# A change to a kernel

A Trainium2 kernel in raw Bass. Each change is traced through the code before it is run; then its result is given, and at the end why.

## The inputs

From the reference program:

~~~python
D_MODEL = 1024
BATCH = 1
SEQ = 256
DEPTH = 2
DEC_BATCH = 1
DEC_SEQ = 512
PAST_LEN = 128
N_MEM = 256
HY_WIDTH = 512
HY_CONV = 3
HY_EMB = 33
HY_BANDS = (HY_EMB - 1) // 2
HY_ORDER = 64
HY_DECAY_TARGET = 1e-2
HY_FAST_PCT = 0.3
HY_SLOW_PCT = 1.5
SSM_WIDTH = 512
SSM_HEAD_DIM = 64
SSM_HEADS = SSM_WIDTH // SSM_HEAD_DIM
SSM_GROUPS = 2
SSM_STATE = 128
SSM_CONV = 5
SSM_CHUNK = 128
BC_WIDTH = SSM_GROUPS * SSM_STATE
XBC_WIDTH = SSM_WIDTH + 2 * BC_WIDTH
MIX_WIDTH = HY_WIDTH + SSM_WIDTH
IN_WIDTH = 3 * HY_WIDTH + SSM_WIDTH + XBC_WIDTH + 2 * SSM_HEADS
XA_HEADS = 4
XA_HEAD_DIM = D_MODEL // XA_HEADS
D_FF = 4 * D_MODEL
EPS = 1e-5
kernel_name = "hyena_ssd_parallel_encoder"
f32 = jnp.float32
~~~

The reference program's inputs, by name, type and shape:

~~~text
x_prompt: float32 [1, 256, 1024]
x_sample: float32 [1, 512, 1024]
mem_prompt: float32 [1, 256, 1024]
mem_sample: float32 [1, 256, 1024]
norm_mix: float32 [2, 1024]
w_in: float32 [2, 1024, 3088]
hy_conv_w: float32 [2, 3, 1536]
hy_conv_b: float32 [2, 1536]
hy_fw1: float32 [2, 33, 64]
hy_fb1: float32 [2, 64]
hy_fw2: float32 [2, 64, 64]
hy_fb2: float32 [2, 64]
hy_fw3: float32 [2, 64, 1024]
hy_fb3: float32 [2, 1024]
hy_sin_freq: float32 [2, 64]
hy_bias: float32 [2, 512]
hy_norm: float32 [2, 512]
ssm_conv_w: float32 [2, 5, 1024]
ssm_conv_b: float32 [2, 1024]
ssm_dt_bias: float32 [2, 2, 8]
ssm_A_log: float32 [2, 2, 8]
ssm_D: float32 [2, 8]
ssm_norm: float32 [2, 512]
w_out: float32 [2, 1024, 1024]
norm_xattn: float32 [2, 1024]
norm_mem: float32 [2, 1024]
w_q: float32 [2, 1024, 1024]
w_kv: float32 [2, 1024, 2048]
w_o: float32 [2, 1024, 1024]
norm_mlp: float32 [2, 1024]
w_up: float32 [2, 1024, 4096]
w_down: float32 [2, 4096, 1024]
norm_final: float32 [1024]
~~~

## The kernel

This version passes the check below. Parts that the changes do not touch are left out, as marked.

~~~python
from contextlib import ExitStack
import numpy as np
import concourse.bass as bass
from concourse import mybir
F32 = mybir.dt.float32
F32R = mybir.dt.float32r
ALU = mybir.AluOpType
ACT = mybir.ActivationFunctionType
AX = mybir.AxisListType
P = 128
DEPTH = 2
D = 1024
KT = D // P
LP, LS = 256, 512
T = LP + LS
TT = T // P
NMEM = 256
M2 = 2 * NMEM
HY = 512
SSM = 512
HEADS = 8
GROUPS = 2
# ... lines 23 to 25 left out
EPS = 1e-5
# ... lines 27 to 29 left out
C_IN, C_GATE, C_OUT, C_V0, C_K, C_V1, C_Q, C_O, C_MLP = 0, 20, 24, 32, 36, 44, 48, 56, 64
CH = C_MLP + 16 * QUARTERS
AHEAD = 2
T_IN, T_OUT, T_K, T_Q, T_O, T_MLP = 0, 20, 28, 36, 44, 52
TILES = T_MLP + 64
N_FEAT, N_WIN, N_FWD, N_INV = 0, 1, 4, 10
DFT = N_INV + 3
# ... lines 37 to 54 left out
for _ in range(3):
    _m, _e = np.frexp(_rest)
    _part = float(np.ldexp(np.round(_m * 2 ** 9) / 2 ** 9, _e)) if len(PI_PARTS) < 2 else float(np.float32(_rest))
# ... lines 58 to 64 stand in the diff
    def link(self, ins):
        ins.then_inc(self.sem, 1)
        self.n += 1
        self.eng.wait_ge(self.sem, self.base + self.n)
def build_trunk(nc, xT, memT, wstream, dft, fw3, params, consts, yT):
    ctx = ExitStack()
    with ctx:
        def sem(name):
            return ctx.enter_context(nc.semaphore(name))
        BASE = 16512
        TB = 4 * KT * T
        oX, oA, oB = BASE, BASE + TB, BASE + 3 * TB
        oRAW = BASE + 5 * TB
        oHI = oRAW + AHEAD * 4096
        oLO = oHI + 2 * 4096
        at = [oLO + 2 * 4096]
        def place(name, shape, off, dt=F32):
            return nc.alloc_sbuf_tensor_at(name, shape, dt, offset=off)
# ... lines 83 to 90 left out
        A_hi, A_lo = place("A_hi", [P, KT, T], oA, F32R), place("A_lo", [P, KT, T], oA + TB, F32R)
        B_hi, B_lo = place("B_hi", [P, KT, T], oB, F32R), place("B_lo", [P, KT, T], oB + TB, F32R)
        raw = place("raw", [P, AHEAD, D], oRAW)
        whi, wlo = place("whi", [P, 2, D], oHI, F32R), place("wlo", [P, 2, D], oLO, F32R)
# ... lines 95 to 97 left out
        rbc = small("rbc", [P, T])
        acc = small("acc", [P, T + 6])
        sq = small("sq", [P, T + 6])
        rmem_bc = small("rmem_bc", [P, M2])
        stat = small("stat", [P, 4, 8])
        rcol, rmem = small("rcol", [P, 8]), small("rmem", [P, 4])
# ... lines 104 to 106 left out
        oE = at[0]
        oRING = oE + 24576 + 4 * 3104
        assert oRING + 8192 <= 229344, oE
        zf = place("zf", [P, 4, T], oB)
        x0f = place("x0f", [P, 4, T], oB + 12288)
        ysum = place("ysum", [P, TT, SSM], oB + 24576)
# ... lines 113 to 115 left out
        gate = place("gate", [P, TT, SSM], oB + 36864)
        bcf = place("bcf", [P, 4, T], oE)
        pad = [place(f"pad{i}", [P, 774], oE + 24576 + 3104 * i) for i in range(2)]
        tap = [place(f"tap{i}", [P, 774], oE + 24576 + 6208 + 3104 * i) for i in range(2)]
        ztok = place("ztok", [P, TT, HY], oE + 24576)
        ring = place("ring", [P, 2, D], oRING)
# ... lines 122 to 124 left out
        ident_r = place("ident_r", [P, P], oRING + 6144, F32R)
        mask_r = place("mask_r", [P, 2, P], oRING + 6656, F32R)
        group_r = place("group_r", [P, 12], oRING + 7680, F32R)
# ... lines 128 to 142 stand in the diff
        dtw = place("dtw", [P, 4, 96], oB + 3072)
        dte = dtw[:, 1, :]
        m_hi, m_lo = place("m_hi", [P, KT, M2], oE, F32R), place("m_lo", [P, KT, M2], oE + 16384, F32R)
# ... lines 146 to 159 left out
        q_prompt = place("q_prompt", [P, 4, LP // 2], oA + 16384)
        itab = place("itab", [P, 3, D], oB)
# ... lines 162 to 165 left out
        G = [ctx.enter_context(nc.psum_tensor(f"G{i}", [P, 1024], F32)) for i in range(2)]
        M = [ctx.enter_context(nc.psum_tensor(f"M{i}", [P, 1024], F32)) for i in range(2)]
        MB = [M[0][:, 0:512], M[0][:, 512:1024], M[1][:, 0:512], M[1][:, 512:1024]]
        GB = [G[0][:, 0:512], G[0][:, 512:1024], G[1][:, 0:512], G[1][:, 512:1024]]
# ... lines 170 to 175 left out
        ident = c_("ident")
# ... lines 177 to 179 left out
        raw_in = [sem(f"raw_in{i}") for i in range(AHEAD)]
        ring_in = [sem(f"ring_in{i}") for i in range(2)]
        mem_in = [sem(f"mem_in{i}") for i in range(2)]
        fw3_in, out_done = sem("fw3_in"), sem("out_done")
        hi_done, neg_done, chunk_used = sem("hi_done"), sem("neg_done"), sem("chunk_used")
        half_used = sem("half_used")
        lo_in = [[sem(f"lo_in{s}_{h}") for h in range(2)] for s in range(2)]
        psum_free = sem("psum_free")
# ... lines 188 to 193 left out
        pre_sq = sem("pre_square")
# ... lines 195 to 201 stand in the diff
        q_cp, itab_in = sem("odd_part_copied"), sem("inverse_tables_in")
        dt_abs, dt_ex = sem("dt_abs"), sem("dt_exp")
        z_t, z_c = sem("z_turned"), sem("z_copied")
        fw_mm, k_cp, nyq, bank_f = sem("forward_dft"), sem("k_copied"), sem("nyquist_copied"), sem("spectrum_done")
        nyq_mm, alt_r = sem("nyquist"), sem("tiles_summed")
        inv_mm, yh_r, yh_s, yh_a = sem("inverse_dft"), sem("hyena_y"), sem("hyena_square"), sem("hyena_acc")
        yh_n, yh_hi, y_rdy = sem("hyena_scaled"), sem("hyena_hi"), sem("mixer_ready")
        x_t, x_c = sem("xs_turned"), sem("xs_copied")
        cum_in, cum_mm, cum_c, cum_e = sem("dA_ready"), sem("cum_product"), sem("cum_copied"), sem("cum_exp")
# ... lines 211 to 218 stand in the diff
        v_ev = sem("v_evacuated")
# ... lines 220 to 226 left out
        def gate_bank(t):
            return GB[t] if t < 4 else MB[t - 2]
# ... lines 229 to 231 left out
        STARTS = (0, 1, 6, 7)
# ... lines 233 to 247 stand in the diff
            sp.dma_start(cst[:, :], consts).then_inc(s_cst, 16)
            for i in range(4):
                if i < AHEAD:
                    sp.dma_start(raw[:, i, :], wstream[i]).then_inc(raw_in[i], 16)
# ... lines 252 to 254 left out
            def chunks(L, first, number):
                with sp.Fori(0, number // AHEAD) as i:
                    for s in range(AHEAD):
                        c = L * CH + i * AHEAD + (first + s)
                        sp.wait_ge(hi_done, c * 2 + 2)
# ... lines 260 to 285 stand in the diff
                    sp.dma_start(raw[:, k % AHEAD, :], wstream[c + AHEAD]).then_inc(raw_in[k % AHEAD], 16)
                    if k < 2:
                        sp.wait_ge(y_rdy, L * 8 + 4)
                    else:
                        sp.wait_ge(m_lod, L * KT + k - 1)
# ... lines 291 to 307 left out
        def _(act):
# ... lines 309 to 315 left out
            def high_part(L, c):
                s = (c + 2) % AHEAD
                act.wait_ge(raw_in[s], L * (CH // AHEAD * 16) + 16 * ((c + 2) // AHEAD + 1))
                split(s, L * CH + c)
# ... lines 320 to 340 left out
            with act.Fori(0, DEPTH) as L:
# ... lines 342 to 344 left out
                for j in range(20):
# ... lines 346 to 374 left out
                    if j >= 8:
# ... lines 376 to 379 left out
                        act.activation(cbs[:, n % 2, :], MB[0][:, 0:P], ACT.Copy).then_inc(cb_c, 1)
                        t, g = n // 2, n % 2
                        for d in range(2):
                            for h in range(4):
# ... lines 384 to 457 stand in the diff
                    for j in range(4):
                        act.wait_ge(yh_r, L * 8 + (n + j + 1))
                        act.activation(yh_sq[j][:, a:b], yf[:, j, a:b], ACT.Square).then_inc(yh_s, 1)
# ... lines 461 to 556 left out
        def diag(pe, L, n):
            t, g = n // 2, n % 2
            pe.wait_ge(ssd_w, L * 12 + n + 1)
            if n >= 1:
                pe.wait_ge(ssd_yf, L * 12 + n)
            for h in range(4):
                c0 = (4 * g + h) * 64
                last = pe.matmul(MB[1][:, h * 64:(h + 1) * 64], wmat[n % 2][:, h, :], xtok[:, t, c0:c0 + 64],
                                 start=True, stop=True)
            last.then_inc(ssd_y, 1)
# ... lines 567 to 577 left out
        def _(pe):
            mm, turn = pe.matmul, pe.transpose
            def three(out, a_hi, a_lo, b_hi, b_lo, start, stop):
                mm(out, a_hi, b_hi, start=start, stop=False)
                mm(out, a_hi, b_lo, start=False, stop=False)
                return mm(out, a_lo, b_hi, start=False, stop=stop)
            def half_in(c, s, h):
                pe.wait_ge(hi_done, c * 2 + (h + 1))
                pe.wait_ge(lo_in[s][h], c * 8 + (16 - 8 * s))
# ... lines 587 to 618 left out
            with pe.Fori(0, DEPTH) as L:
# ... lines 620 to 682 left out
                for n in range(TT * GROUPS):
                    project(8 + n, None, (lambda: diag(pe, L, n - 2)) if n >= 2 else (lambda: blocks(pe, L, 0)) if n else None)
                    if n == 0:
# ... lines 686 to 746 stand in the diff
                        pe.wait_ge(h_up, L * 8 + s)
                        if s >= 2:
                            pe.wait_ge(off_f, L * 8 + (s - 1))
# ... lines 750 to 753 left out
                    if s < NS:
                        pe.wait_ge(xw_r, L * 8 + (s + 1))
                        if s == 0:
                            pe.wait_ge(x_c, L * 9 + 9)
                        for g in range(GROUPS):
# ... lines 759 to 764 stand in the diff
                        last = mm(GB[b][0:1, :], c_("alt", 0, 1), total[:, 0:HY], start=True, stop=True)
                    last.then_inc(nyq_mm, 1)
# ... lines 767 to 783 stand in the diff
                        pe.wait_ge(nyq, L * 2 + 2)
                    for part in range(2):
                        tiles = Z_TILES[j][part]
                        for i, t in enumerate(tiles):
                            o = (part * len(tiles) + i) * P
# ... lines 789 to 823 stand in the diff
                            sine = part == 0 if i < 2 else part == 1
                            last = mm(INV_SAMPLE[jj][:, part * 256:(part + 1) * 256],
                                      spec[:, i, int(sine), jj * P:(jj + 1) * P], tab[:, part * 256:(part + 1) * 256],
# ... lines 827 to 862 stand in the diff
                stat_bcast(L * NORMS + 2, rcol)
# ... lines 864 to 868 left out
                def values(h):
                    for i in range(4):
                        c = (C_V0, C_V1)[h] + i
                        for kk in range(2):
# ... lines 873 to 876 left out
                            for t in range(4):
                                tk = slice(t * P, (t + 1) * P)
# ... lines 879 to 957 left out
        def _(dve):
# ... lines 959 to 1013 left out
            with dve.Fori(0, DEPTH) as L:
# ... lines 1015 to 1154 left out
                take(11)
# ... lines 1156 to 1179 stand in the diff
                    d, t, _ = STEPS[s]
                    dve.wait_ge(st_mm, L * 8 + (s + 1))
                    h = hst[:, d, :]
                    if s not in STARTS:
                        link(tt(heads(h), heads(h), over(dec[:, d, t, :], HEADS, 64), ALU.mult))
                        tt(h, h, S_BANK, ALU.add).then_inc(h_up, 1)
                        dve.wait_ge(h_up, L * 8 + (s + 1))
                def take_off(s):
                    d, _, t = STEPS[s]
# ... lines 1189 to 1216 stand in the diff
                    dve.wait_ge(fw_mm, L * 6 + (j + 1))
                    dve.wait_ge(k_cp, L * 12 + (2 * j + 2))
                    if tile in (2, 4):
                        link(dve.memset(im[0:1, :], 0.0))
                    link(tt(w, bk[0], re, ALU.mult))
                    if tile in (2, 4):
                        r = 32 * (tile // 2 - 1)
                        link(dve.tensor_copy(re[0:1, :], acc[r:r + 1, 0:HY]))
                    link(tt(v, bk[1], re, ALU.mult))
                    link(tt(re, bk[1], im, ALU.mult))
                    link(tt(re, w, re, ALU.subtract))
# ... lines 1228 to 1259 stand in the diff
                        z = yf[:, j, a:b]
                        dve.wait_ge(q_cp, L * 8 + ((j // 2 + 1) * 2 if n == 0 else n + j + 1))
                        link(tt(z[:, 0:half], banks[j][:, 0:half], odd[:, j, :], ALU.add))
                        link(tt(z[:, 2 * half - 1:half - 1:-1], banks[j][:, 0:half], odd[:, j, :], ALU.subtract))
                        tt(z, z, x0f[:, j, a:b], ALU.mult).then_inc(yh_r, 1)
                        if n and j >= 2:
                            hyena_sum(a, b, n, j - 1)
                def hyena_sum(a, b, n, j):
                    dve.wait_ge(yh_s, L * 8 + (n + j + 1))
                    ins = tt(acc[:, a:b], yh_sq[0][:, a:b] if j == 1 else acc[:, a:b], yh_sq[j][:, a:b], ALU.add)
                    if j < 3:
# ... lines 1271 to 1282 stand in the diff
                hyena_sum(LP, T, 4, 3)
                variance(L * NORMS + 2, TT, 1.0 / HY)
# ... lines 1285 to 1446 left out
    chunks = np.zeros((DFT, P, D), np.float32)
# ... lines 1448 to 1450 left out
    for length, t0 in ((LP, 0), (LS, 2)):
# ... lines 1452 to 1457 left out
        chunks[N_FEAT, 65, start] = 1
# ... lines 1459 to 1461 left out
        win = np.exp(-t * deltas)
# ... lines 1463 to 1468 left out
        nt, half = length // P, length // 2
# ... lines 1470 to 1533 left out
~~~

## The check

Each version is built for the chip and then run in the instruction-level simulator with its race detector on. The run must end, and the outputs must be finite and agree with the reference within bounds. A version can fail by a data race, a semaphore race, a deadlock, NaN or inf, wrong values, a read of memory that it has not written, or a refusal by the build. The simulator fills memory that was never written with NaN and refuses most reads of bytes that still belong to an earlier tile.

## Change 1, to the kernel above

~~~diff
--- before.py
+++ after.py
@@ -58,7 +58,7 @@
     PI_PARTS.append(_part)
     _rest -= _part
 ROUND = 1.5 * 2 ** 23
-V_LAYER = 294
+V_LAYER = 286
 class Chain:
     def __init__(self, eng, sem):
         self.eng, self.sem, self.base, self.n = eng, sem, 0, 0
@@ -128,15 +128,15 @@
         ncum = place("ncum", [P, 2, TT, HEADS], oRING + 7744)
         hpm = place("hpm", [P, TT, 2, HY], oA)
         spec = place("spec", [P, 6, 2, HY], oA + 24576)
-        fw3s = place("fw3s", [P, D], oA + 24576 + 16384)
-        fw3d = place("fw3d", [P, 2, HY], oA + 24576 + 20480)
+        win = place("win", [P, 3, D], oA + 24576)
+        fw3_fwd, fw3_bwd = rbc[0:66, 0:HY], sq[0:66, 256:256 + HY]
+        fw3_sum, fw3_dif = rmem_bc[0:66, 0:HY], rbc[0:66, 0:HY]
         xtok = place("xtok", [P, TT, SSM], oE + 12288)
-        btok = place("btok", [P, TT, GROUPS, P], oE)
-        hst = place("hst", [P, 2, SSM], oHI)
-        xw = [place(f"xw{i}", [P, SSM], oHI + 4096 + 2048 * i) for i in range(2)]
-        tmp = place("tmp", [P, SSM], oLO)
-        junk = place("junk", [P, SSM], oLO + 2048)
-        ysf = place("ysf", [P, 4, T], oE + 24576)
+        btok = place("btok", [P, TT, GROUPS, P], oRING)
+        hst = place("hst", [P, 2, SSM], oE + 24576)
+        xw = [place(f"xw{i}", [P, SSM], oE + 24576 + 4096 + 2048 * i) for i in range(2)]
+        tmp = place("tmp", [P, SSM], oRING + 6144)
+        ysf = place("ysf", [P, 4, T], oE + 12288)
         yh_sq = [sq, place("yh_sq1", [P, T], oA + 7 * 3072), place("yh_sq2", [P, T], oA + 6 * 3072), rbc]
         dtf = place("dtf", [P, T], oB)
         cbs = sq[:, 0:256].rearrange("p (a b) -> p a b", a=2)
@@ -195,7 +195,7 @@
         wdt_h, wdt_l, dt_mm = sem("wdt_hi_done"), sem("wdt_lo_done"), sem("dt_taken")
         dt_p, dt_f, dt_t = sem("dt_product"), sem("dt_scaled"), sem("dt_turned")
         conv_x, silu_d = sem("conv_for_silu"), sem("silu_done")
-        gate_ev, gate_raw = sem("gate_evacuated"), sem("gate_copied")
+        gate_mm, gate_ev, win_in = sem("gate_product"), sem("gate_evacuated"), sem("windows_in")
         f_mm, f_arg, f_sin = sem("filter_product"), sem("filter_arg"), sem("filter_sin")
         f_h, z_rdy, fw3_r = sem("filter_ready"), sem("z_ready"), sem("fw3_split")
         fk_mm, fold_h, fold_z = sem("filter_dft"), sem("filters_folded"), sem("z_folded")
@@ -211,8 +211,8 @@
         tab_r, cum_t, cum_hi, wide_r = sem("rounded_tables"), sem("cum_turned"), sem("cum_hi"), sem("cum_spread")
         ssd_mm, cb_c, ssd_e, ssd_w, ssd_y = (sem(n) for n in (
             "ssd_products", "cb_copied", "ssd_exp", "ssd_weights", "ssd_diag"))
-        ssd_yf, xw_r, st_mm, h_up, off_mm, off_f = (sem(n) for n in (
-            "ssd_diag_taken", "xw_ready", "state_product", "state_updated", "off_product", "off_taken"))
+        ssd_yf, xw_r, st_mm, h_up, off_mm, off_f, off_add = (sem(n) for n in (
+            "ssd_diag_taken", "xw_ready", "state_product", "state_updated", "off_product", "off_taken", "off_added"))
         yg_r, yg_s, ys_v, ys_q, ys_r, ys_n, ys_t, ys_c, ys_hi = (sem(n) for n in (
             "gated_ready", "gated_square", "ssm_var", "ssm_std", "ssm_rcol", "ssm_scaled", "ssm_turned", "ssm_copied", "ssm_hi"))
         m_hid, m_lod = sem("mem_hi_done"), sem("mem_lo_done")
@@ -233,15 +233,16 @@
         NS = len(STEPS)
         TILE_ORDER = (0, 1, 4, 5, 2, 3)
         Z_TILES = (((3, 5), (2, 4)), ((3, 5), (2, 4)), ((0,), (1,)), ((1,), (0,)), ((2,), (5,)), ((4,), (3,)))
-        K_BANKS, S_BANK, O_BANK = (MB[0], MB[1]), MB[2], MB[3]
+        K_BANKS, S_BANK, O_BANK = ((MB[0], MB[1]), (MB[2], MB[3])), MB[0], MB[1]
         Z_BANKS = ((GB[0], GB[1]), (GB[2], GB[3]))
         INV_SAMPLE = MB
-        INV_PROMPT = [GB[2 + j // 2][:, (j % 2) * 256:(j % 2) * 256 + 256] for j in range(4)]
+        INV_PROMPT = [GB[j // 2][:, (j % 2) * 256:(j % 2) * 256 + 256] for j in range(4)]
         Y_BANKS = (GB[0], GB[1])
-        B_BANKS = (MB[2], MB[3], MB[0])
+        B_BANKS = (MB[0], MB[1], MB[0])
         def ring_value(L, n):
-            per_layer = 16 * (N_INV // 2)
-            return L * per_layer + 16 * (n // 2 + 1)
+            if n == N_FEAT:
+                return L * 64 + 16
+            return L * (64 if n % 2 == 0 else 48) + 16 * ((n - N_FWD) // 2 + (2 if n % 2 == 0 else 1))
         block = ctx.enter_context(nc.Block())
         @block.sync
         def _(sp):
@@ -260,26 +261,32 @@
                         sp.dma_start(raw[:, s, :], wstream[c + AHEAD]).then_inc(raw_in[s], 16)
             with sp.Fori(0, DEPTH) as L:
                 sp.dma_start(ring[0:33, 0, 0:T], dft[N_FEAT][0:33, 0:T]).then_inc(ring_in[0], 16)
-                chunks(L, 0, C_OUT)
-                for n in range(1, N_INV):
-                    if n == 6:
+                chunks(L, 0, C_GATE + 2)
+                sp.wait_ge(psum_free, L * TILES + 20 + 2)
+                sp.dma_start(fw3_fwd, fw3[L][0:66, 0:HY]).then_inc(fw3_in, 16)
+                sp.dma_start(fw3_bwd, fw3[L][0:66, HY:D]).then_inc(fw3_in, 16)
+                sp.dma_start(acc[64:66, 0:T], dft[N_FEAT][64:66, 0:T]).then_inc(fw3_in, 16)
+                for k in range(2):
+                    c = L * CH + C_GATE + 2 + k
+                    if k == 1:
+                        sp.wait_ge(chunk_used, L * CH + (C_GATE + 2))
+                        for n in range(3):
+                            sp.dma_start(win[:, n, :], dft[N_WIN + n]).then_inc(win_in, 16)
+                    sp.wait_ge(hi_done, c * 2 + 2)
+                    sp.dma_start(raw[:, k, :], wstream[c + AHEAD]).then_inc(raw_in[k], 16)
+                for n in range(N_FWD, N_INV):
+                    u = n - 2
+                    if n == N_FWD:
+                        sp.wait_ge(off_add, L * 8 + 8)
+                    elif u in (N_FWD, N_FWD + 1, N_FWD + 3):
+                        sp.wait_ge(fk_mm, L * 12 + (2, 4, None, 8)[u - N_FWD])
+                    elif u == N_FWD + 2:
+                        sp.wait_ge(fw_mm, L * 6 + 2)
+                    sp.dma_start(ring[:, n % 2, :], dft[n]).then_inc(ring_in[n % 2], 16)
+                    if n == N_FWD + 3:
                         sp.wait_ge(z_t, L * TT + TT)
                         for i in range(3):
                             sp.dma_start(itab[:, i, :], dft[N_INV + i]).then_inc(itab_in, 16)
-                    if n == 1:
-                        sp.wait_ge(chunk_used, L * CH + (C_GATE + 4))
-                        sp.dma_start(fw3s[0:66, :], fw3[L][0:66, :]).then_inc(fw3_in, 16)
-                        sp.dma_start(acc[64:66, 0:T], dft[N_FEAT][64:66, 0:T]).then_inc(fw3_in, 16)
-                    u = n - 2
-                    if u == N_FEAT:
-                        sp.wait_ge(f_mm, L * 8 + 1)
-                    elif N_WIN <= u < N_FWD:
-                        sp.wait_ge(f_h, L * TT + 2 * (u - N_WIN + 1))
-                    elif u in (N_FWD, N_FWD + 1, N_FWD + 3, N_FWD + 4):
-                        sp.wait_ge(fk_mm, L * 12 + (2, 4, None, 8, 10)[u - N_FWD])
-                    elif u == N_FWD + 2:
-                        sp.wait_ge(fw_mm, L * 6 + 2)
-                    sp.dma_start(ring[:, n % 2, :], dft[n]).then_inc(ring_in[n % 2], 16)
                 for k in range(KT):
                     c = L * CH + C_OUT + k
                     sp.wait_ge(hi_done, c * 2 + 2)
@@ -384,74 +391,89 @@
                                 ins = act.activation(expd[2 * (n % 2) + d][:, h, :], MB[2 + d][:, h * P:(h + 1) * P], ACT.Exp,
                                                      bias=ncum[:, d, t, 4 * g + h:4 * g + h + 1])
                             ins.then_inc(ssd_e, 1)
-                def copy_z(t):
-                    act.wait_ge(z_t, L * TT + t + 1)
-                    act.activation(ztok[:, t, :], MB[t % 2], ACT.Copy).then_inc(z_c, 1)
-                act.preload_act_table(ACT.Silu)
-                for j in range(2):
-                    high_part(L, C_GATE + j)
-                for t in range(4):
-                    copy_z(t)
-                act.wait_ge(chunk_used, L * CH + (C_GATE + 4))
-                act.wait_ge(ssd_y, L * 12 + 12)
-                for t in (4, 5, 0, 1):
-                    act.activation(gate[:, t, :], gate_bank(t), ACT.Silu,
-                                   scale=rcol[:, t:t + 1]).then_inc(gate_ev, 1)
-                    if t == 5:
-                        copy_z(4)
-                        copy_z(5)
-                act.wait_ge(gate_raw, L * 2 + 2)
-                for t in (2, 3):
-                    act.activation(gate[:, t, :], gate[:, t, :], ACT.Silu).then_inc(gate_ev, 1)
-                act.wait_ge(x_t, L * 9 + 9)
-                for i in range(3):
+                def copy_b(i):
+                    act.wait_ge(x_t, L * 9 + (7 + i))
                     act.activation(btok[:, 2 * i:2 * i + 2, :, :], B_BANKS[i].rearrange("p (t g n) -> p t g n", t=2, g=2),
                                    ACT.Copy).then_inc(x_c, 1)
                 def first_state(s):
                     act.wait_ge(st_mm, L * 8 + (s + 1))
                     act.activation(hst[:, STEPS[s][0], :], S_BANK, ACT.Copy).then_inc(h_up, 1)
-                for j in range(6):
-                    for part in range(2):
-                        act.wait_ge(fk_mm, L * 12 + (2 * j + part + 1))
-                        act.activation(spec[:, TILE_ORDER[j], part, :], K_BANKS[part], ACT.Copy).then_inc(k_cp, 1)
-                        if j == 0:
-                            first_state(part)
-                    if j == 1:
-                        act.wait_ge(nyq_mm, L + 1)
-                        act.activation(acc[0:1, 0:HY], GB[2][0:1, :], ACT.Copy).then_inc(nyq, 1)
-                        act.activation(acc[32:33, 0:HY], GB[3][0:1, :], ACT.Copy).then_inc(nyq, 1)
-                    if j in (2, 3):
-                        first_state(4 + j)
-                for t in range(TT):
-                    act.wait_ge(yg_r, L * TT + t + 1)
-                    act.activation(junk[:, :], ysum[:, t, :], ACT.Square,
-                                   accum_out=stat[:, 2, t:t + 1]).then_inc(yg_s, 1)
-                    act.wait_ge(yg_s, L * TT + t + 1)
-                for c in (2, 3):
-                    high_part(L, C_GATE + c)
-                act.preload_act_table(ACT.Sqrt)
-                act.wait_ge(ys_v, L + 1)
-                act.activation(stat[:, 1, 0:TT], stat[:, 3, 0:TT], ACT.Sqrt).then_inc(ys_q, 1)
-                act.wait_ge(ys_r, L + 1)
+                def gates(t):
+                    if t < TT - 1:
+                        act.wait_ge(gate_mm, L * (TT - 1) + (t + 1))
+                    else:
+                        act.wait_ge(chunk_used, L * CH + (C_GATE + 4))
+                    act.activation(gate[:, t, :], gate_bank(t), ACT.Silu, scale=rcol[:, t:t + 1]).then_inc(gate_ev, 1)
+                def copy_z(t):
+                    act.wait_ge(z_t, L * TT + t + 1)
+                    act.activation(ztok[:, t, :], MB[t % 4], ACT.Copy).then_inc(z_c, 1)
+                def copy_k(j, part):
+                    act.wait_ge(fk_mm, L * 12 + (2 * j + part + 1))
+                    act.activation(spec[:, TILE_ORDER[j], part, :], K_BANKS[j % 2][part], ACT.Copy).then_inc(k_cp, 1)
+                def scale_y(t):
+                    act.activation(ysum[:, t, :], ysum[:, t, :], ACT.Copy, scale=stat[:, 2, t:t + 1]).then_inc(ys_n, 1)
                 def copy_y(t):
                     act.wait_ge(ys_t, L * TT + t + 1)
                     act.activation(ysf[:, :, t * P:(t + 1) * P], Y_BANKS[t % 2].rearrange("p (j t) -> p j t", j=4),
                                    ACT.Copy).then_inc(ys_c, 1)
                 def copy_odd(n, dst, banks):
-                    act.wait_ge(inv_mm, L * 5 + 4 + n)
+                    act.wait_ge(inv_mm, L * 5 + (3, 5)[n])
                     half = dst.shape[2]
                     for j in range(4):
                         act.activation(dst[:, j, :], banks[j][:, half:2 * half], ACT.Copy).then_inc(q_cp, 1)
+                act.preload_act_table(ACT.Silu)
+                high_part(L, C_GATE)
+                for i in range(3):
+                    copy_b(i)
+                first_state(0)
+                first_state(1)
+                high_part(L, C_GATE + 1)
+                high_part(L, C_GATE + 2)
+                act.wait_ge(ssd_y, L * 12 + 12)
+                gates(0)
+                gates(1)
+                first_state(6)
+                gates(2)
+                first_state(7)
+                for t in (3, 4, 5):
+                    gates(t)
+                high_part(L, C_GATE + 3)
                 for t in range(TT):
-                    act.activation(ysum[:, t, :], ysum[:, t, :], ACT.Copy, scale=stat[:, 2, t:t + 1]).then_inc(ys_n, 1)
-                    if t:
-                        copy_y(t - 1)
-                    if t == 3:
-                        copy_odd(0, q_prompt, INV_PROMPT)
-                copy_y(TT - 1)
+                    copy_z(t)
+                    act.wait_ge(yg_r, L * TT + t + 1)
+                    act.activation(gate[:, t, :], ysum[:, t, :], ACT.Square,
+                                   accum_out=stat[:, 2, t:t + 1]).then_inc(yg_s, 1)
+                    act.wait_ge(yg_s, L * TT + t + 1)
+                act.preload_act_table(ACT.Sqrt)
+                act.wait_ge(ys_v, L + 1)
+                act.activation(stat[:, 1, 0:TT], stat[:, 3, 0:TT], ACT.Sqrt).then_inc(ys_q, 1)
+                act.wait_ge(ys_r, L + 1)
+                scale_y(0)
+                scale_y(1)
+                copy_k(0, 0)
+                scale_y(2)
+                scale_y(3)
+                copy_k(0, 1)
+                scale_y(4)
+                scale_y(5)
+                copy_k(1, 0)
+                copy_y(0)
+                copy_y(1)
+                copy_k(1, 1)
+                copy_y(2)
+                copy_y(3)
+                act.wait_ge(nyq_mm, L + 1)
+                act.activation(acc[0:1, 0:HY], GB[2][0:1, :], ACT.Copy).then_inc(nyq, 1)
+                act.activation(acc[32:33, 0:HY], GB[3][0:1, :], ACT.Copy).then_inc(nyq, 1)
+                copy_y(4)
+                copy_y(5)
+                for j in range(2, 6):
+                    for part in range(2):
+                        copy_k(j, part)
                 act.wait_ge(ys_c, L * TT + TT)
                 for j in range(4):
                     act.activation(A_hi[:, j, :], ysf[:, j, :], ACT.Copy, scale=par_("snorm", j)).then_inc(ys_hi, 1)
+                copy_odd(0, q_prompt, INV_PROMPT)
                 for n, (a, b) in ((0, SEGS[0]), (4, SEGS[1])):
                     if n:
                         copy_odd(1, q_sample, INV_SAMPLE)
@@ -686,61 +708,6 @@
                         turn_cum()
                     else:
                         blocks(pe, L, n)
-                def turn_z(t):
-                    if t == 0:
-                        pe.wait_ge(fold_z, L + 1)
-                        pe.wait_ge(cb_c, L * 12 + 12)
-                    if t == 1:
-                        pe.wait_ge(ssd_yf, L * 12 + 12)
-                    if t >= 2:
-                        pe.wait_ge(z_c, L * TT + (t - 1))
-                    for j in range(4):
-                        last = turn(MB[t % 2][:, j * P:(j + 1) * P], zf[:, j, t * P:(t + 1) * P], ident)
-                    last.then_inc(z_t, 1)
-                pe.wait_ge(psum_free, L * TILES + 20 + 2)
-                for i in range(4):
-                    for h in range(2):
-                        half_in(L * CH + (C_GATE + i), i % 2, h)
-                    for t in range(TT):
-                        if i == 0 and t == 4:
-                            diag(pe, L, TT * GROUPS - 2)
-                            pe.wait_ge(ssd_e, L * 24 + 24)
-                        for kk in range(2):
-                            if t == TT - 1 and kk == 1:
-                                last_g.then_inc(half_used, 1)
-                            k = 2 * i + kk
-                            tk = slice(t * P, (t + 1) * P)
-                            last_g = three(gate_bank(t), A_hi[:, k, tk], A_lo[:, k, tk],
-                                           whi[:, i % 2, kk * 512:(kk + 1) * 512], wlo[:, i % 2, kk * 512:(kk + 1) * 512],
-                                           k == 0, k == KT - 1)
-                        if i == 1 and t == 2:
-                            diag(pe, L, TT * GROUPS - 1)
-                        if i >= 2 and t % 3 == 2:
-                            turn_z(2 * (i - 2) + t // 3)
-                    last_g.then_inc(chunk_used, 1)
-                turn_z(4)
-                turn_z(5)
-                pe.wait_ge(gate_ev, L * TT + 2)
-                for i in range(3):
-                    if i == 2:
-                        pe.wait_ge(z_c, L * TT + 5)
-                    for j in range(4):
-                        t = 2 * i + j // 2
-                        last = turn(B_BANKS[i][:, j * P:(j + 1) * P], bcf[:, j % 2, t * P:(t + 1) * P], ident)
-                    last.then_inc(x_t, 1)
-                pe.wait_ge(f_sin, L * 2 + 2)
-                pe.wait_ge(fw3_r, L * 2 + 2)
-                for i, t in enumerate((2, 3, 4, 5, 0, 1)):
-                    if i == 0:
-                        pe.wait_ge(gate_raw, L * 2 + 2)
-                    elif i == 1:
-                        pe.wait_ge(gate_ev, L * TT + 4)
-                    else:
-                        pe.wait_ge(f_h, L * TT + (i - 1))
-                    for h in range(2):
-                        last = mm(G[1 - i % 2][:, h * 512:(h + 1) * 512], acc[0:66, t * P:(t + 1) * P],
-                                  fw3d[0:66, h, :], start=True, stop=True)
-                    last.then_inc(f_mm, 1)
                 def handed(s):
                     if s >= 1:
                         d, _, t = STEPS[s - 1]
@@ -759,6 +726,71 @@
                             last = mm(S_BANK[:, g * 256:(g + 1) * 256], btok[:, STEPS[s][1], g, :],
                                       xw[s % 2][:, g * 256:(g + 1) * 256], start=True, stop=True)
                         last.then_inc(st_mm, 1)
+                def turn_b(i):
+                    if i == 0:
+                        pe.wait_ge(cb_c, L * 12 + 12)
+                    elif i == 1:
+                        pe.wait_ge(ssd_yf, L * 12 + 12)
+                    else:
+                        pe.wait_ge(x_c, L * 9 + 7)
+                    for j in range(4):
+                        t = 2 * i + j // 2
+                        last = turn(B_BANKS[i][:, j * P:(j + 1) * P], bcf[:, j % 2, t * P:(t + 1) * P], ident)
+                    last.then_inc(x_t, 1)
+                def beside_gate(u):
+                    if u == 1:
+                        diag(pe, L, TT * GROUPS - 2)
+                    elif u == 3:
+                        pe.wait_ge(ssd_e, L * 24 + 24)
+                    elif u == 4:
+                        diag(pe, L, TT * GROUPS - 1)
+                    elif u in (5, 7, 8):
+                        turn_b((5, 7, 8).index(u))
+                    elif u in (9, 10, 12, 14, 16, 18, 20, 21, 22):
+                        handed((9, 10, 12, 14, 16, 18, 20, 21, 22).index(u))
+                pe.wait_ge(psum_free, L * TILES + 20 + 2)
+                for i in range(4):
+                    for h in range(2):
+                        half_in(L * CH + (C_GATE + i), i % 2, h)
+                    for t in range(TT):
+                        for kk in range(2):
+                            if t == TT - 1 and kk == 1:
+                                last_g.then_inc(half_used, 1)
+                            k = 2 * i + kk
+                            tk = slice(t * P, (t + 1) * P)
+                            last_g = three(gate_bank(t), A_hi[:, k, tk], A_lo[:, k, tk],
+                                           whi[:, i % 2, kk * 512:(kk + 1) * 512], wlo[:, i % 2, kk * 512:(kk + 1) * 512],
+                                           k == 0, k == KT - 1)
+                        if i == 3 and t < TT - 1:
+                            last_g.then_inc(gate_mm, 1)
+                        if t == TT - 1:
+                            last_g.then_inc(chunk_used, 1)
+                        beside_gate(6 * i + t)
+                def turn_z(t):
+                    if t == 0:
+                        pe.wait_ge(fold_z, L + 1)
+                        pe.wait_ge(h_up, L * 8 + 8)
+                    elif t == 1:
+                        pe.wait_ge(off_add, L * 8 + 8)
+                    elif t < 4:
+                        pe.wait_ge(gate_ev, L * TT + (t + 3))
+                    else:
+                        pe.wait_ge(z_c, L * TT + (t - 3))
+                    for j in range(4):
+                        last = turn(MB[t % 4][:, j * P:(j + 1) * P], zf[:, j, t * P:(t + 1) * P], ident)
+                    last.then_inc(z_t, 1)
+                pe.wait_ge(f_sin, L * 2 + 2)
+                pe.wait_ge(fw3_r, L * 2 + 2)
+                for i, t in enumerate((2, 3, 4, 5, 0, 1)):
+                    if i < 2:
+                        pe.wait_ge(gate_ev, L * TT + (4, 2)[i])
+                    else:
+                        pe.wait_ge(f_h, L * TT + (i - 1))
+                    for h in range(2):
+                        last = mm(G[1 - i % 2][:, h * 512:(h + 1) * 512], acc[0:66, t * P:(t + 1) * P],
+                                  (fw3_sum, fw3_dif)[h], start=True, stop=True)
+                    last.then_inc(f_mm, 1)
+                    turn_z(i)
                 def nyquist():
                     pe.wait_ge(alt_r, L * 2 + 2)
                     for b, total in ((2, sq), (3, rbc)):
@@ -767,17 +799,14 @@
                 def table(n):
                     pe.wait_ge(ring_in[n % 2], ring_value(L, n))
                     return ring[:, n % 2, :]
-                def filter_dft(j, tab, t0, nt, due=((), ())):
-                    for part in range(2):
-                        if j:
-                            pe.wait_ge(k_cp, L * 12 + (2 * j - 1 + part))
-                        for t in range(nt):
-                            o = (part * nt + t) * P
-                            last = mm(K_BANKS[part], tab[:, o:o + P], hpm[:, t0 + t, part, :], start=(t == 0), stop=(t == nt - 1))
-                        last.then_inc(fk_mm, 1)
-                        for step in due[part]:
-                            handed(step)
-                def z_dft(j, tab, due=()):
+                def filter_dft(j, tab, t0, nt, part):
+                    if j >= 2:
+                        pe.wait_ge(k_cp, L * 12 + (2 * j - 3 + part))
+                    for t in range(nt):
+                        o = (part * nt + t) * P
+                        last = mm(K_BANKS[j % 2][part], tab[:, o:o + P], hpm[:, t0 + t, part, :], start=(t == 0), stop=(t == nt - 1))
+                    last.then_inc(fk_mm, 1)
+                def z_dft(j, tab):
                     if j >= 2:
                         pe.wait_ge(bank_f, L * 6 + (j - 1))
                     elif j == 1:
@@ -789,35 +818,49 @@
                             last = mm(Z_BANKS[j % 2][part], tab[:, o:o + P], ztok[:, t, :], start=(i == 0),
                                       stop=(i == len(tiles) - 1))
                     last.then_inc(fw_mm, 1)
-                    for step in due:
-                        handed(step)
-                tab = table(N_FWD)
-                pe.wait_ge(x_c, L * 9 + 9)
-                pe.wait_ge(f_h, L * TT + TT)
-                filter_dft(0, tab, 2, 4, ((0,), (1,)))
-                filter_dft(1, table(N_FWD + 1), 2, 4, ((2,), (3,)))
-                nyquist()
-                tab = table(N_FWD + 2)
-                z_dft(0, tab[:, 0:512], (4,))
-                z_dft(1, tab[:, 512:1024], (5,))
-                tab = table(N_FWD + 3)
-                filter_dft(2, tab[:, 0:512], 0, 2, ((), (6,)))
-                filter_dft(3, tab[:, 512:1024], 0, 2, ((), (7,)))
-                tab = table(N_FWD + 4)
-                z_dft(2, tab[:, 0:256])
-                z_dft(3, tab[:, 256:512], (8,))
-                pe.wait_ge(fold_h, L + 1)
-                filter_dft(4, tab[:, 512:1024], 2, 2)
-                tab_z = table(N_FWD + 5)
-                filter_dft(5, tab_z[:, 0:512], 4, 2)
-                z_dft(4, tab_z[:, 512:768])
                 def turn_y(t):
                     pe.wait_ge(ys_n, L * TT + t + 1)
+                    if t == 0:
+                        pe.wait_ge(f_h, L * TT + TT)
                     if t >= 2:
                         pe.wait_ge(ys_c, L * TT + (t - 1))
                     for j in range(4):
                         last = turn(Y_BANKS[t % 2][:, j * P:(j + 1) * P], ysum[:, t, j * P:(j + 1) * P], ident)
                     last.then_inc(ys_t, 1)
+                tab = table(N_FWD)
+                pe.wait_ge(f_h, L * TT + 4)
+                for part in range(2):
+                    pe.wait_ge(z_c, L * TT + (5 + part))
+                    filter_dft(0, tab, 2, 4, part)
+                tab = table(N_FWD + 1)
+                filter_dft(1, tab, 2, 4, 0)
+                turn_y(0)
+                turn_y(1)
+                filter_dft(1, tab, 2, 4, 1)
+                turn_y(2)
+                turn_y(3)
+                nyquist()
+                turn_y(4)
+                turn_y(5)
+                tab = table(N_FWD + 2)
+                pe.wait_ge(ys_c, L * TT + TT)
+                z_dft(0, tab[:, 0:512])
+                z_dft(1, tab[:, 512:1024])
+                tab = table(N_FWD + 3)
+                for j in (2, 3):
+                    for part in range(2):
+                        filter_dft(j, tab[:, (j - 2) * 512:(j - 1) * 512], 0, 2, part)
+                tab = table(N_FWD + 4)
+                z_dft(2, tab[:, 0:256])
+                z_dft(3, tab[:, 256:512])
+                pe.wait_ge(fold_h, L + 1)
+                for part in range(2):
+                    filter_dft(4, tab[:, 512:1024], 2, 2, part)
+                tab_z = table(N_FWD + 5)
+                for part in range(2):
+                    filter_dft(5, tab_z[:, 0:512], 4, 2, part)
+                z_dft(4, tab_z[:, 512:768])
+                z_dft(5, tab_z[:, 768:1024])
                 def inverse_sample(i, tab):
                     for jj in range(4):
                         for part in range(2):
@@ -827,36 +870,24 @@
                                       start=(i == 0 and part == 0), stop=(i == 3 and part == 1))
                     last.then_inc(inv_mm, 1)
                 pe.wait_ge(itab_in, L * 48 + 48)
-                tab = itab[:, 0, :]
                 pe.wait_ge(k_cp, L * 12 + 12)
-                pe.wait_ge(off_f, L * 8 + 8)
-                inverse_sample(0, tab[:, 0:512])
-                inverse_sample(1, tab[:, 512:1024])
-                z_dft(5, tab_z[:, 768:1024])
-                tab = itab[:, 1, :]
+                inverse_sample(0, itab[:, 0, 0:512])
+                inverse_sample(1, itab[:, 0, 512:1024])
                 pe.wait_ge(bank_f, L * 6 + 5)
-                inverse_sample(2, tab[:, 0:512])
-                turn_y(0)
-                turn_y(1)
-                pe.wait_ge(bank_f, L * 6 + 6)
-                tab_p = itab[:, 2, :]
                 for jj in range(4):
                     for part in range(2):
                         for i in range(2):
                             o = (2 * part + i) * P
                             last = mm(INV_PROMPT[jj][:, part * P:(part + 1) * P],
-                                      spec[:, 4 + i, int(part != i), jj * P:(jj + 1) * P], tab_p[:, o:o + P],
+                                      spec[:, 4 + i, int(part != i), jj * P:(jj + 1) * P], itab[:, 2, o:o + P],
                                       start=(i == 0), stop=(i == 1))
                 last.then_inc(inv_mm, 1)
-                turn_y(2)
-                turn_y(3)
-                inverse_sample(3, tab[:, 512:1024])
-                turn_y(4)
-                turn_y(5)
+                inverse_sample(2, itab[:, 1, 0:512])
+                pe.wait_ge(bank_f, L * 6 + 6)
+                inverse_sample(3, itab[:, 1, 512:1024])
                 first = [(L * CH + C_OUT + s, s, L * TILES + T_OUT + s, s, xa) for s in range(2)]
-                pe.wait_ge(ys_c, L * TT + TT)
+                pe.wait_ge(yh_r, L * 8 + 4)
                 tile(*first[0], (y_rdy, L * 8), None, SEGS, (0, 4))
-                pe.wait_ge(yh_r, L * 8 + 4)
                 tile(*first[1], None, None, SEGS, (0, 4))
                 pe.wait_ge(yh_a, L * 2 + 2)
                 stat_sum()
@@ -1156,24 +1187,12 @@
                 def pair(a, b):
                     link(tt(a, a, b, ALU.add))
                     return stt(out=b, in0=b, scalar=-2.0, in1=a, op0=ALU.mult, op1=ALU.add)
-                zs = zf[:, :, LP:T].rearrange("p j (s c) -> p j s c", s=4)
-                zp = zf[:, :, 0:LP].rearrange("p j (s c) -> p j s c", s=2)
-                link(pair(zs[:, :, 0, :], zs[:, :, 3, ::-1]))
-                link(pair(zs[:, :, 2, :], zs[:, :, 1, ::-1]))
-                link(pair(zs[:, :, 0, :], zs[:, :, 2, :]))
-                link(pair(zs[:, :, 3, :], zs[:, :, 1, :]))
-                pair(zp[:, :, 0, :], zp[:, :, 1, ::-1]).then_inc(fold_z, 1)
-                dve.wait_ge(chunk_used, L * CH + (C_GATE + 4))
-                for t in (2, 3):
-                    ts(gate[:, t, :], gate_bank(t), rcol[:, t:t + 1], None, ALU.mult).then_inc(gate_raw, 1)
                 dve.wait_ge(cum_e, L * 3 + 3)
                 link(tt(flat(wst), flat(wst), flat(dt_), ALU.mult))
                 def heads(a):
                     return a.rearrange("p (h c) -> p h c", h=HEADS)
                 def weighted(s):
                     d, t, _ = STEPS[s]
-                    if s == 0:
-                        dve.wait_ge(chunk_used, L * CH + (C_GATE + 4))
                     tt(heads(xw[s % 2][:, :]), heads(xtok[:, t, :]), over(wst[:, d, t, :], HEADS, 64),
                        ALU.mult).then_inc(xw_r, 1)
                 def update(s):
@@ -1189,28 +1208,50 @@
                     dve.wait_ge(off_mm, L * 8 + (s + 1))
                     tt(heads(tmp[:, :]), heads(O_BANK), over(ecum[:, d, t, :], HEADS, 64), ALU.mult).then_inc(off_f, 1)
                     dve.wait_ge(off_f, L * 8 + (s + 1))
-                    link(tt(ysum[:, t, :], ysum[:, t, :], tmp[:, :], ALU.add))
-                dve.wait_ge(fw3_in, L * 32 + 32)
-                for part, op in enumerate((ALU.add, ALU.subtract)):
-                    tt(fw3d[0:66, part, :], fw3s[0:66, 0:HY], fw3s[0:66, HY:D], op).then_inc(fw3_r, 1)
+                    tt(ysum[:, t, :], ysum[:, t, :], tmp[:, :], ALU.add).then_inc(off_add, 1)
+                    dve.wait_ge(off_add, L * 8 + (s + 1))
                 weighted(0)
                 weighted(1)
+                zs = zf[:, :, LP:T].rearrange("p j (s c) -> p j s c", s=4)
+                zp = zf[:, :, 0:LP].rearrange("p j (s c) -> p j s c", s=2)
+                link(pair(zs[:, :, 0, :], zs[:, :, 3, ::-1]))
+                link(pair(zs[:, :, 2, :], zs[:, :, 1, ::-1]))
+                link(pair(zs[:, :, 0, :], zs[:, :, 2, :]))
+                link(pair(zs[:, :, 3, :], zs[:, :, 1, :]))
+                pair(zp[:, :, 0, :], zp[:, :, 1, ::-1]).then_inc(fold_z, 1)
+                dve.wait_ge(fw3_in, L * 48 + 48)
+                tt(fw3_sum, fw3_fwd, fw3_bwd, ALU.add).then_inc(fw3_r, 1)
+                dve.wait_ge(fw3_r, L * 2 + 1)
+                tt(fw3_dif, fw3_fwd, fw3_bwd, ALU.subtract).then_inc(fw3_r, 1)
+                for s in range(NS):
+                    update(s)
+                    if s + 2 < NS:
+                        weighted(s + 2)
+                    if s >= 1:
+                        take_off(s - 1)
+                take_off(NS - 1)
                 for i, t in enumerate((2, 3, 4, 5, 0, 1)):
-                    n = N_WIN + i // 2
                     dve.wait_ge(f_mm, L * 8 + (3 + i))
-                    dve.wait_ge(ring_in[n % 2], ring_value(L, n))
-                    win = ring[:, n % 2, (i % 2) * HY:(i % 2 + 1) * HY]
+                    if i % 2 == 0:
+                        dve.wait_ge(win_in, L * 48 + 16 * (i // 2 + 1))
+                    part = win[:, i // 2, (i % 2) * HY:(i % 2 + 1) * HY]
                     ins = tt(hpm[:, t, :, :], G[1 - i % 2][:, :].rearrange("p (a b) -> p a b", a=2),
-                             win.rearrange("p (a b) -> p a b", a=1).to_broadcast([P, 2, HY]), ALU.mult)
+                             part.rearrange("p (a b) -> p a b", a=1).to_broadcast([P, 2, HY]), ALU.mult)
                     if t in (0, 2):
                         link(ins)
                         ins = tt(hpm[0:1, t, 0, :], hpm[0:1, t, 0, :], hpm[0:1, t, 1, :], ALU.add)
                     ins.then_inc(f_h, 1)
+                    dve.wait_ge(gate_ev, L * TT + (i + 1))
+                    tt(ysum[:, i, :], ysum[:, i, :], gate[:, i, :], ALU.mult).then_inc(yg_r, 1)
                 dve.wait_ge(f_h, L * TT + TT)
                 link(tt(sq[:, 0:HY], hpm[:, 2, 0, :], hpm[:, 3, 0, :], ALU.add))
                 link(tt(sq[:, 0:HY], sq[:, 0:HY], hpm[:, 4, 0, :], ALU.add))
                 tt(sq[:, 0:HY], sq[:, 0:HY], hpm[:, 5, 0, :], ALU.add).then_inc(alt_r, 1)
                 tt(rbc[:, 0:HY], hpm[:, 0, 0, :], hpm[:, 1, 0, :], ALU.add).then_inc(alt_r, 1)
+                dve.wait_ge(yg_s, L * TT + TT)
+                ts(stat[:, 3, 0:TT], stat[:, 2, 0:TT], 1.0 / SSM, EPS, ALU.mult, ALU.add).then_inc(ys_v, 1)
+                dve.wait_ge(ys_q, L + 1)
+                dve.reciprocal(stat[:, 2, 0:TT], stat[:, 1, 0:TT]).then_inc(ys_r, 1)
                 def spectrum(j):
                     bk, tile = Z_BANKS[j % 2], TILE_ORDER[j]
                     re, im, v, w = spec[:, tile, 0, :], spec[:, tile, 1, :], rbc[:, 0:HY], sq[:, 0:HY]
@@ -1228,32 +1269,11 @@
                     link(tt(im, bk[0], im, ALU.mult))
                     tt(im, im, v, ALU.add).then_inc(bank_f, 1)
                     dve.wait_ge(bank_f, L * 6 + (j + 1))
-                for s in range(NS):
-                    update(s)
-                    if s + 2 < NS:
-                        weighted(s + 2)
-                    if s >= 1:
-                        take_off(s - 1)
-                    if s == 4:
-                        dve.wait_ge(fk_mm, L * 12 + 4)
-                        pair(hpm[:, 2:4, :, :], hpm[:, 4:6, :, :]).then_inc(fold_h, 1)
-                    if s == 5:
-                        dve.wait_ge(nyq, L * 2 + 2)
-                        spectrum(0)
-                    if s == 6:
-                        spectrum(1)
-                take_off(NS - 1)
-                spectrum(2)
-                dve.wait_ge(gate_ev, L * TT + TT)
-                for t in range(TT):
-                    tt(ysum[:, t, :], ysum[:, t, :], gate[:, t, :], ALU.mult).then_inc(yg_r, 1)
-                spectrum(3)
-                spectrum(4)
-                dve.wait_ge(yg_s, L * TT + TT)
-                ts(stat[:, 3, 0:TT], stat[:, 2, 0:TT], 1.0 / SSM, EPS, ALU.mult, ALU.add).then_inc(ys_v, 1)
-                dve.wait_ge(ys_q, L + 1)
-                dve.reciprocal(stat[:, 2, 0:TT], stat[:, 1, 0:TT]).then_inc(ys_r, 1)
-                spectrum(5)
+                dve.wait_ge(fk_mm, L * 12 + 4)
+                pair(hpm[:, 2:4, :, :], hpm[:, 4:6, :, :]).then_inc(fold_h, 1)
+                dve.wait_ge(nyq, L * 2 + 2)
+                for j in range(6):
+                    spectrum(j)
                 def hyena(a, b, banks, odd, n):
                     half = (b - a) // 2
                     for j in range(4):
@@ -1271,12 +1291,17 @@
                         link(ins)
                     else:
                         ins.then_inc(yh_a, 1)
-                hyena(0, LP, INV_PROMPT, q_prompt, 0)
-                dve.wait_ge(inv_mm, L * 5 + 3)
-                for j in range(4):
+                def low_y(j):
                     dve.wait_ge(ys_hi, L * 4 + (j + 1))
                     stt(out=A_lo[:, j, :], in0=ysf[:, j, :], scalar=par_("snorm", j), in1=f(A_hi[:, j, :]),
                         op0=ALU.mult, op1=ALU.subtract).then_inc(y_rdy, 1)
+                dve.wait_ge(inv_mm, L * 5 + 2)
+                low_y(0)
+                low_y(1)
+                hyena(0, LP, INV_PROMPT, q_prompt, 0)
+                dve.wait_ge(inv_mm, L * 5 + 4)
+                low_y(2)
+                low_y(3)
                 for j in range(1, 4):
                     hyena_sum(0, LP, 0, j)
                 hyena(LP, T, INV_SAMPLE, q_sample, 4)
~~~

### Trace

1. The hunks in order.
 - `V_LAYER` goes from 294 to 286.
 - Placements: `win` at oA+24576; `fw3_*` as views of `rbc`, `sq` and `rmem_bc`; `btok` and `tmp` in the ring; `hst` and `xw` at oE+24576; `ysf` at oE+12288; `junk` removed.
 - Semaphores: `gate_mm`, `win_in` and `off_add` are new, `gate_raw` is gone.
 - Banks: `K_BANKS` doubles to MB[0..3], `S_BANK`/`O_BANK` become MB[0]/MB[1], `INV_PROMPT` moves to G[0], `B_BANKS` to MB[0], MB[1], MB[0]. `ring_value` is rewritten.
 - SP: fw3 and windows load early, and the ring carries only n=4..9 after the features.
 - ACT: a new order of copies, gates and squares.
 - PE: turns of B and state steps run beside the gate products; `turn_z` runs beside the filter; the inverse order is new.
 - DVE: all state steps come before the filter, all spectra after it, and `low_y` is split.

2. `V_LAYER`. The only link that disappears is in `take_off`, run NS=8 times; it now increments `off_add`. The folds and `pair` keep their links. 294−8=286 agrees.

3. Ring counts. `ring_in[0]` gets the features and n=4, 6, 8, so 64 per layer, and values 32, 48, 64. `ring_in[1]` gets n=5, 7, 9: 16, 32, 48 of 48. `fw3_in` has three DMAs for 48, and `win_in` three for 48. All match the waits. Slot reuse: n=6 waits `fk_mm` 2, n=7 waits 4, n=8 waits `fw_mm` 2, n=9 waits `fk_mm` 8; each is the last reader of that slot.

4. Does the ring overwrite `btok` or `tmp`? `btok` is 6·2·128·4=6144 bytes, and `tmp` takes 6144..8192, over `ident_r`, `mask_r`, `group_r` and `ncum`. n=4 waits `off_add` 8, which follows `off_mm` 8 and hence every state product; n=5 is behind it on SP. `tmp` is first written after `off_mm` 1, which PE issues after `ssd_e` 24, so the exponentials have used `ncum`. `btok` is written after `x_t` 7, behind diag(11) and its `ssd_w` 12. What lines 122-124 place there is left out.

5. Windows over A_lo. `win` is 12288 bytes, A_lo k=0..3. SP waits `chunk_used` C_GATE+2, so products i=0, 1 (k=0..3) are done. `spec` tile 0 overlies window 0, tile 1 window 1, tile 2 window 2. `filter_dft(0)` waits `f_h` 4, so windows 0 and 1 have been read before `copy_k(0,·)` and `copy_k(1,·)`. Tile 2 is written at j=4, long after `f_h` 6.

6. fw3 views. The DMA into `rbc` and `sq` waits `psum_free` 22, all twenty input tiles. `cbs` occupies only sq[0:256]; `fw3_bwd` starts at 256. `fw3_dif` overwrites `rbc` element for element after `fw3_r` reached 2L+1. The alternating sums rewrite `rbc` after `f_mm` 8. Whether `rmem_bc` is rebuilt per layer, and other uses of `acc` and `sq` then, are in lines left out, so they decide nothing here.

7. Banks during the gate. diag uses MB[1] at u=1, 4; `turn_b(0)` takes MB[0] after `cb_c` 12, `turn_b(1)` MB[1] after `ssd_yf` 12, `turn_b(2)` MB[0] after `x_c` 7. `handed(0)` at u=9 waits `x_c` 9, so MB[0] and MB[1] are both drained. MB[2], MB[3] become gate banks at t=4, behind `ssd_e` 24 at u=3.

8. Can the gate loop stall? ACT splits chunk 22 first, which can need at most the end of chunk 20 (u=5, signalled before `turn_b(0)`). Then the three copies; `turn_b(2)` needs only the first. First_state(0), (1) need u=9, 10, in the i=1 pass whose chunk was split earlier. The split of 23 needs chunk 21 (u=11), that of 24 needs chunk 22 (u=17). Between them `handed(2)` needs DVE and `h_up` 2 from first_state(1); `handed(3)` and `handed(4)` need DVE only. At u=20 `handed(6)` gives `st_mm` 7; ACT has gates 0 and 1 ready and reaches first_state(6), giving `h_up` 7 for `handed(7)`; gates(2) has its `gate_mm` 3 already. `handed(8)` waits `h_up` 8 from first_state(7). DVE's fw3 wait hangs on SP behind `hi_done` and `psum_free` only. No cycle.

9. `h_up` is raised by ACT and DVE. Values 1, 2 are ACT, 3..6 DVE, 7, 8 ACT, and each needs an `st_mm` that PE issues after the previous `h_up`. The sequence is fixed. `hst` is rewritten by first_state(6) after `handed(6)`, whose wait `h_up` 6 covers the last DVE write; the output read stands in lines partly left out.

10. `turn_z` and ztok. z0 takes MB[0] after `h_up` 8, z1 MB[1] after `off_add` 8, z2 and z3 MB[2], MB[3] after `gate_ev` 5, 6, z4 and z5 after `z_c` 1, 2. ztok covers `hst` and `xw`, whose PE reads precede the turns. ACT alternates `copy_z(t)` with `yg_r` t+1; DVE reaches that after `f_mm` 3+t, which PE issues before `turn_z(t)`. It advances.

11. Filter banks. i=0 uses G[1] after `gate_ev` 4, i=1 G[0] after 2. `filter_dft(0)` waits `z_c` 5, 6 for MB[0], MB[1]; j=2 part 0 waits `k_cp` 1. y0 uses GB[0] after `f_h` 6. PE and ACT interleave: filter 1 part 1 follows turn_y(1), and ACT's `copy_k(1,1)` follows copy_y(1); turn_y(2) needs `ys_c` 1. Nyquist precedes turn_y(4) on both. `z_dft(0)` waits `ys_c` 6.

12. Inverse. The order is sample 0, 1, prompt, sample 2, 3: `inv_mm` 1..5. Odd copies wait 3 and 5, as needed. Prompt takes G[0] after `bank_f` 5, the reader of `z_dft(4)`. `low_y(0,1)` write bytes 0..6144 of `spec`, tiles 0 and 1, after `inv_mm` 2; `low_y(2,3)` reach tile 2, after `inv_mm` 4. A_hi overwrites `hpm` after the last `fk_mm`. hyena's `q_cp` rule of pairs keeps ACT off GB[j//2] while DVE reads it, which matters because the Trainium skill's PSUM page says any two engines on one bank and quadrant collide, reads included. The output tile in G[0] waits `yh_r` 4.

13. `ysf` at oE+12288 lies over `xtok`, dead after `xw_r` 8, which PE met. Later it meets `m_hi` tiles 6, 7; those writers are left out, but ACT must first pass `yh_r` 8, behind every `low_y` on DVE if they follow the squares. The place of `yf` is left out.

14. No printed line gives a fault. The riskiest new access is `low_y` writing A_lo over `spec` before the inverse ends, closed by `dve.wait_ge(inv_mm, L*5 + 2)` and `+ 4`. The remaining doubt is with the early loads into `rbc`, `sq` and `acc` and the write of `rmem_bc`, some of whose other users are unseen. The forecast is a pass.

Verdict before the run: it passes the check (chance of passing: 68 in 100).

### Result

The version failed with a semaphore race.

~~~text
SemaphoreRace: DVE (I-13700) waits for semaphore $149 windows_in >= 16, which can be met by SP (I-226) (incremented it to 16) and also by SP (I-228) (incremented it to 48): on hardware the wait may pass after either.
~~~

## Trying a fix

DVE's first window wait, `dve.wait_ge(win_in, L * 48 + 16 * (i // 2 + 1))`, asks for 16 at `i == 0` in the first layer. SP starts all three `win` DMAs in its `for n in range(3)` loop, each adding 16 to `win_in`, with no wait between them. The message's I-226 brings the count to 16 and I-228 to 48. The uncounted increments come neither after the wait nor after the counted one, so a later window can satisfy it; the wait for 32 has the same slip. The change set this off with the shared semaphore and stepped waits. A repair must count all three or give each window its own semaphore. One wait for `L * 48 + 48` suffices and leaves the early loads alone. `fw3_in` and `itab_in` already wait for their full 48.

~~~diff
--- before.py
+++ after.py
@@ -1233,6 +1233,6 @@
                 for i, t in enumerate((2, 3, 4, 5, 0, 1)):
                     dve.wait_ge(f_mm, L * 8 + (3 + i))
-                    if i % 2 == 0:
-                        dve.wait_ge(win_in, L * 48 + 16 * (i // 2 + 1))
+                    if i == 0:
+                        dve.wait_ge(win_in, L * 48 + 48)
                     part = win[:, i // 2, (i % 2) * HY:(i % 2 + 1) * HY]
                     ins = tt(hpm[:, t, :, :], G[1 - i % 2][:, :].rearrange("p (a b) -> p a b", a=2),
~~~

All three window increments are now counted before `hpm` is first written, and the next layer's window loads wait for `chunk_used` of a later gate pass, behind this wait. No link is added, so `V_LAYER` stays 286. SP starts the windows without needing any filter result, so no cycle appears. The remaining risk is a second fault hidden by the first, chiefly in the early loads into `rbc`, `sq` and `acc`, some of whose other users are left out. Chance of passing: 77 in 100.

The patched version passed the check.

The pass confirms the cause: with all three increments counted before the first window is read, the race is gone, and no second fault showed in the simulator; the patched version was not run on a chip. The patch cures the fault. It also makes DVE's multiplies by window 0 wait for windows 1 and 2, which they do not read. A semaphore for each window, incremented by that window's DMA, would not add that order. The two repairs named before the run are not the only ones: SP could also wait for one window's full count before it starts the next.

## Why change 1 failed

The rule is that, among equal DMA increments like these, an increment which a wait does not count is safe only when it is ordered after the wait or after the increments counted. DMAs started in order may complete in any order. The removed code kept to this: the windows went through `ring`, on alternating `ring_in` semaphores, and the third was issued only behind `f_h`, after the first had been used.

A chip could read a window before it has landed. The Trainium skill's DMA page says that the engine completions of a later DMA on the same semaphore can fill the count, and reports stale partitions from it. The loads are issued early, so all may in practice have landed; no printed wait guarantees that.

The trace in hindsight. Step 3 went wrong: "`fw3_in` has three DMAs for 48, and `win_in` three for 48. All match the waits." For these two semaphores it checked only the totals. They differ: DVE waits on `fw3_in` once, for the full sum, while `win_in` is also waited on at partial sums. The loop `for n in range(3)` with no wait inside it, beside `16 * (i // 2 + 1)`, showed the fault before the run.

Step 5 is right about the overlay order, but it did not ask which window a count of 16 proves. Step 14's claim that no printed line gives a fault is false. Its doubt about the early loads into `rbc`, `sq` and `acc` and the write of `rmem_bc` was not borne out: the patched version passed with them unchanged.

To carry over. When a change moves loads onto a shared semaphore, check each wait below the total of the DMAs that can be in flight together: only the full sum proves any one of them has landed.
